# A change to a kernel

A Trainium2 kernel in Tile. Each change is traced through the code before it is run; then its result is given, and at the end why.

## The inputs

From the reference program:

~~~python
D_MODEL = 1024
BATCH = 1
SEQ = 2048
DEPTH = 2
D_MIX = D_MODEL
GLA_HEADS = 4
GLA_DK = 64
GLA_DV = 128
GLA_WIDTH = GLA_HEADS * GLA_DV
GLA_KEY_WIDTH = GLA_HEADS * GLA_DK
GLA_GATE_RANK = 16
GLA_GATE_TEMP = 16.0
GLA_CHUNK = 64
MLA_HEADS = 4
MLA_NOPE = 128
MLA_ROPE = 64
MLA_QK = MLA_NOPE + MLA_ROPE
MLA_DV = 128
MLA_WIDTH = MLA_HEADS * MLA_DV
MLA_Q_RANK = 256
MLA_KV_RANK = 128
ROPE_THETA = 10000.0
Q_BLOCK = 128
EPS = 1e-6
IN_SPLITS = (GLA_KEY_WIDTH, GLA_KEY_WIDTH, GLA_WIDTH, GLA_GATE_RANK, GLA_WIDTH,
             MLA_Q_RANK, MLA_KV_RANK, MLA_ROPE, MLA_WIDTH)
D_IN = sum(IN_SPLITS)
kernel_name = "hymba_gla_mla_hybrid_trunk"
_drawn_inputs = setup_inputs
def setup_inputs(seed: int = 0) -> dict:
    key = jax.random.key(seed)
    ks = jax.random.split(key, 16)
    f32 = jnp.float32
    def w(k, shape, fan_in):
        return jax.random.normal(k, shape, f32) * (fan_in ** -0.5)
    def gain(k, shape):
        return 1.0 + 0.02 * jax.random.normal(k, shape, f32)
    x = jax.random.normal(ks[0], (BATCH, SEQ, D_MODEL), f32)
    offsets = jax.random.randint(ks[1], (BATCH, 1), 0, 1024, dtype=jnp.int32)
    positions = offsets + jnp.arange(SEQ, dtype=jnp.int32)[None, :]
    return {
        "x": x,
        "positions": positions,
        "norm_g": gain(ks[2], (DEPTH, D_MODEL)),
        "w_in": w(ks[3], (DEPTH, D_MODEL, D_IN), D_MODEL),
        "w_gla_gate_up": w(ks[4], (DEPTH, GLA_GATE_RANK, GLA_KEY_WIDTH), GLA_GATE_RANK),
        "b_gla_gate": 0.01 * jax.random.normal(ks[5], (DEPTH, GLA_KEY_WIDTH), f32),
        "gla_norm_g": gain(ks[6], (DEPTH, GLA_DV)),
        "mla_q_norm_g": gain(ks[7], (DEPTH, MLA_Q_RANK)),
        "w_uq": w(ks[8], (DEPTH, MLA_Q_RANK, MLA_HEADS * MLA_QK), MLA_Q_RANK),
        "mla_kv_norm_g": gain(ks[9], (DEPTH, MLA_KV_RANK)),
        "w_ukv": w(ks[10], (DEPTH, MLA_KV_RANK, MLA_HEADS * (MLA_NOPE + MLA_DV)), MLA_KV_RANK),
        "q_head_g": gain(ks[11], (DEPTH, MLA_QK)),
        "k_head_g": gain(ks[12], (DEPTH, MLA_QK)),
        "w_out": w(ks[13], (DEPTH, D_MIX, D_MODEL), D_MIX),
    }
def setup_inputs(seed=0):
    import zlib
    import numpy as np
    out = dict(_drawn_inputs(seed))
    spreads = {}
    factors = {'b_gla_gate': 8.0,
     'gla_norm_g': 4.583,
     'mla_q_norm_g': 8.0,
     'mla_kv_norm_g': 8.0,
     'q_head_g': 8.0,
     'k_head_g': 8.0}
    for name, (base, spread) in spreads.items():
        noise = np.random.default_rng([zlib.crc32(name.encode()), seed]).standard_normal(out[name].shape)
        drawn = base * np.exp(spread * noise) if base else spread * noise
        out[name] = __import__('jax').numpy.asarray(drawn.astype(out[name].dtype))
    for name, factor in factors.items():
        out[name] = (out[name] * factor).astype(out[name].dtype)
    return out
~~~

## The kernel

This version passes the check below. Parts that the changes do not touch are left out, as marked.

~~~python
import math
from contextlib import ExitStack
import numpy as np
import concourse.bass as bass
import concourse.tile as tile
from concourse import mybir
from concourse._compat import with_exitstack
F32 = mybir.dt.float32
F32R = mybir.dt.float32r
I32 = mybir.dt.int32
AF = mybir.ActivationFunctionType
ALU = mybir.AluOpType
AX = mybir.AxisListType
PSUM = bass.MemoryType.PSUM
DRAM = bass.MemoryType.DRAM
P = 128
S = 2048
D = 1024
NT = S // P
KT = D // P
DEPTH = 2
# ... lines 22 to 26 left out
QD = 512
NQD = S // QD
# ... lines 29 to 40 left out
def trunk(ctx: ExitStack, tc: tile.TileContext, x, xT, xt, positions, w_mi, w_qk, w_v, w_gt, w_mg, pk, w3s,
          w_uq, w_ukv, w_out, consts, out):
    nc = tc.nc
    V, A, T, G = nc.vector, nc.scalar, nc.tensor, nc.gpsimd
    def dma(o, i):
        nc.sync.dma_start(out=o, in_=i)
    cp = ctx.enter_context(tc.tile_pool(name="cp", bufs=1))
# ... lines 48 to 50 left out
    dp = ctx.enter_context(tc.tile_pool(name="dp", bufs=1, space=DRAM))
# ... lines 52 to 57 left out
    ones = cp.tile([P, 2], F32, name="ones")
    kpe = cp.tile([P, NT, 64], F32, name="kpe")
    cos = cp.tile([P, NT, 32], F32, name="cos")
    sin = cp.tile([P, NT, 32], F32, name="sin")
    nsin = cp.tile([P, NT, 32], F32, name="nsin")
    v3 = cp.tile([P, NT, 3], F32, name="v3")
# ... lines 64 to 70 stand in the diff
    def unit(shape, dt, name):
        return up.tile(shape, dt, tag="u", name=name)
    def tr(o, i):
        k = i.shape[0]
        T.transpose(o, i, ident[:k, :k])
    def mm3(o, lh, ll, rh, rl, start, stop):
        T.matmul(o, lhsT=lh, rhs=rh, start=start, stop=False)
        T.matmul(o, lhsT=lh, rhs=rl, start=False, stop=False)
        T.matmul(o, lhsT=ll, rhs=rh, start=False, stop=stop)
    def rsq(pool, v, n, y, tag, bufs=2):
        l = pool.tile([P, n], F32, tag=tag + "l", name="rl", bufs=bufs)
        A.activation(out=l, in_=v, func=AF.Ln)
        y0 = pool.tile([P, n], F32, tag=tag + "y", name="ry", bufs=bufs)
        A.activation(out=y0, in_=l, func=AF.Exp, scale=-0.5)
        q = pool.tile([P, n], F32, tag=tag + "q", name="rq", bufs=bufs)
        V.tensor_tensor(out=q, in0=y0, in1=y0, op=ALU.mult)
        V.tensor_tensor(out=q, in0=q, in1=v, op=ALU.mult)
        V.tensor_scalar(out=q, in0=q, scalar1=-0.5, scalar2=1.5, op0=ALU.mult, op1=ALU.add)
        V.tensor_tensor(out=y, in0=y0, in1=q, op=ALU.mult)
    def addeps(v):
        V.tensor_scalar(out=v, in0=v, scalar1=EPS, scalar2=None, op0=ALU.add)
    def logsig(pool, z, n, tag, bufs=2, a=None):
        if a is None:
            a = pool.tile([P, n], F32, tag=tag, name="ls_a", bufs=bufs)
        A.activation(out=a, in_=z, func=AF.Abs)
        A.activation(out=a, in_=a, func=AF.Exp, scale=-1.0)
        A.activation(out=a, in_=a, func=AF.Ln, bias=1.0)
        V.scalar_tensor_tensor(out=a, in0=z, scalar=0.0, in1=a, op0=ALU.min, op1=ALU.subtract)
# ... lines 99 to 106 left out
        V.tensor_scalar(out=m, in0=z, scalar1=r, scalar2=None, op0=ALU.mult)
        logsig(pool, m, 512, tag, a=a)
        A.activation(out=a, in_=a, func=AF.Exp)
        V.tensor_tensor(out=a, in0=m, in1=a, op=ALU.mult)
        return a
    od = [dp.tile([P, 512], F32, name=f"od{t}") for t in range(NT)]
    G.memset(ones, 1.0)
# ... lines 114 to 116 left out
    def rotary(pool, ps):
# ... lines 118 to 121 left out
        V.tensor_tensor(out=ang, in0=pos.unsqueeze(2).broadcast_to([P, NT, 32]),
                        in1=cst[:, C_IF:C_IF + 32].unsqueeze(1).broadcast_to([P, NT, 32]), op=ALU.mult)
        kk = pool.tile([P, NT, 32], F32, tag="osn", name="kk")
        magic = 1.5 * 2.0 ** 23
        V.tensor_scalar(out=kk, in0=ang, scalar1=float(np.float32(1.0 / (2 * math.pi))), scalar2=magic,
                        op0=ALU.mult, op1=ALU.add)
        V.tensor_scalar(out=kk, in0=kk, scalar1=-magic, scalar2=None, op0=ALU.add)
        rest = 2 * math.pi
        for i in range(5):
# ... lines 131 to 135 left out
            V.scalar_tensor_tensor(out=ang, in0=kk, scalar=-c, in1=ang, op0=ALU.mult, op1=ALU.add)
            rest -= c
        lim = 3.1415925
        V.tensor_scalar(out=ang, in0=ang, scalar1=lim, scalar2=-lim, op0=ALU.min, op1=ALU.max)
        V.tensor_scalar(out=kk, in0=ang, scalar1=-1.0, scalar2=None, op0=ALU.mult)
        V.tensor_tensor(out=kk, in0=ang, in1=kk, op=ALU.max)
        V.tensor_scalar(out=kk, in0=kk, scalar1=-1.0, scalar2=math.pi / 2, op0=ALU.mult, op1=ALU.add)
        A.activation(out=cos, in_=kk, func=AF.Sin)
        tc.keep_in_program_order(A.activation(out=sin, in_=ang, func=AF.Sin))
        tc.keep_in_program_order(A.preload_act_table_set("natural_log_exp_and_others"))
        V.tensor_scalar(out=nsin, in0=sin, scalar1=-1.0, scalar2=None, op0=ALU.mult)
    def rope(eng, pool, o, i, n, c, s, ns, tag, u=None):
# ... lines 148 to 155 left out
        eng.tensor_tensor(out=o, in0=u, in1=w, op=ALU.add)
    def layer_g8(l):
        r = smalls[l]
        r["pk"] = lp.tile([P, 142], F32, name="pk")
        dma(r["pk"][:, 0:14], pk[l, :, 0:14])
        r["g8"], r["glag"], r["mqg"], r["mkvg"] = (r["pk"][:, a:b] for a, b in ((0, 8), (8, 9), (9, 11), (11, 12)))
    def layer_small(l):
        r = smalls[l]
        dma(r["pk"][:, 14:142], pk[l, :, 14:142])
# ... lines 165 to 167 left out
        dma(w3, w3s[l])
# ... lines 169 to 175 left out
        def finish():
            sc = 192.0 ** -0.5
            tc.keep_in_program_order(V.tensor_tensor(out=r["gqk"], in0=qk2[:, 0:1], in1=qk2[:, 1:2], op=ALU.mult))
            tc.keep_in_program_order(V.tensor_scalar(out=r["gqk"], in0=r["gqk"], scalar1=sc, scalar2=None, op0=ALU.mult))
            tc.keep_in_program_order(V.tensor_scalar(out=r["gqr"], in0=r["gqr"], scalar1=sc, scalar2=None, op0=ALU.mult))
        r["finish"] = finish
    def wchunk(stage, kk, src, cols, n, name, scale, lo=None, us=None, halves=(0, 1)):
        us, pieces = wpieces(stage, kk, src, cols, n, name, scale, lo, us, halves)
# ... lines 184 to 187 left out
    def wpieces(stage, kk, src, cols, n, name, scale, lo=None, us=None, halves=(0, 1)):
# ... lines 189 to 192 left out
        def load(half, k0):
# ... lines 194 to 198 left out
            if laid:
                dma(st, src[:, half * 4 + k0:half * 4 + k0 + kk, :])
                return
            for c, c_src, w in cols:
                dma(st[:, :, c:c + w], src[r0:r0 + kk * P, c_src:c_src + w].rearrange("(k p) c -> p k c", p=P))
        def split(half, k0):
            st = sts.pop((half, k0))
            hi, ll = us["h", half][:, k0:k0 + kk, :], us["l", half][:, k0:k0 + kk, :]
            if scale[0] == "rows":
                for k in range(kk):
                    g = scale[1][:, half * 4 + k0 + k:half * 4 + k0 + k + 1]
                    if lo is G and (k0 + k) % 2 == 1:
                        G.tensor_scalar(out=st[:, k, :], in0=st[:, k, :], scalar1=g, scalar2=None, op0=ALU.mult)
                        A.activation(out=hi[:, k, :], in_=st[:, k, :], func=AF.Copy)
                        G.tensor_tensor(out=ll[:, k, :], in0=st[:, k, :], in1=hi[:, k, :].bitcast(F32),
                                        op=ALU.subtract)
                        continue
                    A.activation(out=hi[:, k, :], in_=st[:, k, :], func=AF.Copy, scale=g)
                    V.scalar_tensor_tensor(out=ll[:, k, :], in0=st[:, k, :], scalar=g,
                                           in1=hi[:, k, :].bitcast(F32), op0=ALU.mult, op1=ALU.subtract)
            elif half == 0 and lo is V:
                A.activation(out=hi, in_=st, func=AF.Copy, scale=scale[1])
                V.scalar_tensor_tensor(out=ll, in0=st, scalar=scale[1], in1=hi.bitcast(F32),
                                       op0=ALU.mult, op1=ALU.subtract)
            else:
                if half == 0:
                    A.activation(out=st, in_=st, func=AF.Copy, scale=scale[1])
# ... lines 226 to 229 left out
    def split_small(stage, src, n, g, hi, lo):
        sv = stage()[:, 0:n]
        dma(sv, src)
        A.activation(out=hi, in_=sv, func=AF.Copy, scale=g)
        V.scalar_tensor_tensor(out=lo, in0=sv, scalar=g, in1=hi.bitcast(F32), op0=ALU.mult, op1=ALU.subtract)
# ... lines 235 to 257 left out
    def block(o, hT, us, n, ins=None):
        for k in range(KT):
            wh, wl = wk(us, k, n)
            mm3(o[:, 0:n], hT[:, 0, k, :], hT[:, 1, k, :], wh, wl, k == 0, k == KT - 1)
            for f in (ins or {}).get(k, ()):
                f()
    def open_work(st, l):
        wp = st.enter_context(tc.tile_pool(name=f"wp{l}", bufs=2, reuse_waits="tile"))
        pp = st.enter_context(tc.tile_pool(name=f"pp{l}", bufs=1, space=PSUM, reuse_waits="tile"))
        return wp, pp
    def acc(pp, name):
        return pp.tile([P, 512], F32, tag="acc", name=name, bufs=4)
    def gps(pp, shape, name):
        return pp.tile(shape, F32, tag="g", name=name, bufs=3)
    def x_tile(wp, name):
        return wp.tile([P, D], F32, tag="x", name=name, bufs=3)
    def hT_tile(name):
        return hp.tile([P, 2, KT, P], F32R, tag="hT", name=name)
    def x_src(l, t):
        return xt[t] if l == 0 else xd[t // 4][:, t % 4]
    def split_x(xs, hT, half, lo=None):
        ks = slice(half * 4, half * 4 + 4)
        xv = xs.rearrange("p (k c) -> p k c", k=KT)[:, ks, :]
        A.activation(out=hT[:, 0, ks, :], in_=xv, func=AF.Copy)
        (lo or V).tensor_tensor(out=hT[:, 1, ks, :], in0=xv, in1=hT[:, 0, ks, :].bitcast(F32), op=ALU.subtract)
    def norm(pool, v, t, n):
        addeps(v)
        r = pool.tile([P, n], F32, tag=f"xs{n}", name="xs", bufs=1)
        rsq(pool, v, n, r, f"xr{n}", 1)
# ... lines 287 to 298 stand in the diff
        Z = w1.tile([P, 2, 256], F32, name="Z", bufs=1)
        V.memset(lr.bitcast(F32), 0.0)
        V.memset(lr[:, :, 0:3:2, 16:17].bitcast(F32), 1.0)
        V.memset(Z, 0.0)
        lrTs, las, gts, lns, ops, qks, vps, glas = ({} for _ in range(8))
        xs, sss, hTs = {}, {}, dict(hT01)
        def prep_x(t):
            xs[t] = x_tile(wp, "xt")
            for ks in ((slice(0, 512), slice(512, 1024)) if l == 0 and t == 0 else (slice(0, D),)):
                dma(xs[t][:, ks], x_src(l, t).rearrange("p k c -> p (k c)")[:, ks])
        def prep_h(t, half):
            if half == 0:
                hTs[t] = hT_tile("hT")
            split_x(xs[t], hTs[t], half)
        def norm_load(t):
# ... lines 314 to 330 stand in the diff
            V.tensor_scalar(out=lt[:, 0:3:2, 0:16], in0=mi[:, 448:464].unsqueeze(1).broadcast_to([P, 2, 16]),
                            scalar1=r, scalar2=None, op0=ALU.mult)
            V.scalar_tensor_tensor(out=lt[:, 1, 0:16], in0=mi[:, 448:464], scalar=r, in1=lt[:, 0, 0:16].bitcast(F32),
                                   op0=ALU.mult, op1=ALU.subtract)
            v = v3[:, t, :]
            jk = w1.tile([P, 256], F32, tag="jk", name="jk", bufs=1)
            A.activation(out=jk, in_=mi[:, 0:256], func=AF.Square, scale=1.0 / 16.0, accum_out=v[:, 0:1])
            A.activation(out=jk[:, 0:128], in_=mi[:, 256:384], func=AF.Square, scale=128.0 ** -0.5,
                         accum_out=v[:, 1:2])
            A.activation(out=jk[:, 128:192], in_=mi[:, 384:448], func=AF.Square, scale=192.0 ** -0.5,
                         accum_out=v[:, 2:3])
            V.tensor_scalar(out=v, in0=v, scalar1=rt[:, t, 2:3], scalar2=EPS, op0=ALU.mult, op1=ALU.add)
            r2 = w1.tile([P, 2], F32, name="r2")
            rsq(w1, v[:, 0:2], 2, r2, "lr2")
            V.tensor_scalar(out=r2, in0=r2, scalar1=r, scalar2=None, op0=ALU.mult)
            ln = w1.tile([P, 512], F32, tag="vs", name="ln")
# ... lines 347 to 351 left out
        def lat_t(t):
            ps = gps(pp, [P, 4, P], "tp")
            ln = lns.pop(t)
# ... lines 355 to 357 left out
        def gates_a(t):
            ps = gps(pp, [P, 4, P], "tp")
            tr(ps[0:96, 0, :], lr[:, t % 2].rearrange("p a b -> p (a b)").bitcast(F32))
            lrT = w1.tile([96, P], F32R, name="lrT", bufs=1)
            A.activation(out=lrT, in_=ps[0:96, 0, :], func=AF.Copy)
            lrTs[t] = lrT
        def gates_b(t):
            lg = gps(pp, [P, 512], "lg")
            T.matmul(lg[:, 0:256], lhsT=lrTs.pop(t), rhs=sm["w3"], start=True, stop=True)
            la = logsig(w1, lg[:, 0:256], 256, "la", 1)
            lah = w1.tile([P, 2, 256], F32R, name="lah", bufs=1)
# ... lines 369 to 371 left out
        def gates_c(t):
            la, lah = las.pop(t)
            bp = gps(pp, [P, 512], "bp")
            for i in range(2):
                T.matmul(bp[:, 0:256], lhsT=tri_r, rhs=lah[:, i, :], start=(i == 0), stop=(i == 1))
            for p in range(2):
                T.matmul(bp[:, 256 + 2 * p:258 + 2 * p], lhsT=la[:, p * P:(p + 1) * P], rhs=ind,
                         start=True, stop=True)
            ep = w1.tile([P, 256], F32, name="ep", bufs=1)
            en = w1.tile([P, 256], F32, name="en", bufs=1)
            es = w1.tile([P, 2, 2], F32, name="es", bufs=3)
            A.activation(out=ep, in_=bp[:, 0:256], func=AF.Exp)
            A.activation(out=en, in_=bp[:, 0:256], func=AF.Exp, scale=-1.0)
# ... lines 385 to 387 left out
        def gla_b(t, qk):
            ep, en, es = gts.pop(t)
            qkp = w1.tile([P, 512], F32, name="qkp", bufs=1)
# ... lines 391 to 395 left out
            if t > 0:
                dd = w1.tile([P, 2], F32, name="dd")
                V.tensor_tensor(out=dd, in0=es[:, :, 0], in1=e2p[0], op=ALU.mult)
                Tt = w1.tile([P, 2, 256], F32, name="Tt", bufs=1)
# ... lines 400 to 410 left out
        def gla_qT(t):
            qkp, kq = glas[t]["qkp"], glas[t]["kq"]
            ps = gps(pp, [P, 4, P], "tp")
            for j in range(4):
                tr(ps[:, j, :], qkp[:, j * P:(j + 1) * P])
            qkT = w1.tile([P, 4, P], F32, name="qkT", bufs=1)
# ... lines 417 to 422 left out
        def gla_at(t):
            qkT = glas[t]["qkT"]
            am = w1.tile([P, 4, P], F32, name="am", bufs=1)
            ats = [gps(pp, [P, 2, P], "at") for _ in range(2)]
            for p in range(2):
                for r in range(2):
                    rows = slice(r * 64, r * 64 + 64)
                    T.matmul(ats[r][:, p, :], lhsT=qkT[rows, 2 + p, :], rhs=qkT[rows, p, :],
# ... lines 431 to 435 left out
        def gla_v(t, vp):
            vs = w1.tile([P, 512], F32, tag="vs", name="vs")
            A.activation(out=vs, in_=vp, func=AF.Copy, scale=rt[:, t, 0:1])
            vr = wp.tile([P, 2, 512], F32R, tag="stg", name="vr", bufs=3)
            A.activation(out=vr[:, 0, :], in_=vp, func=AF.Copy, scale=rt[:, t, 0:1])
            V.tensor_tensor(out=vr[:, 1, :], in0=vs, in1=vr[:, 0, :].bitcast(F32), op=ALU.subtract)
            glas[t]["vs"], glas[t]["vr"] = vs, vr
        def gla_kv(t):
            Tt, kq, vr = glas[t]["Tt"], glas[t]["kq"], glas[t]["vr"]
            kv = gps(pp, [P, 2, 256], "kv")
# ... lines 446 to 448 left out
            for rows, cols in ((slice(0, 64), slice(0, 128)), (slice(64, 128), slice(128, 256))):
                if t == 0:
                    V.tensor_copy(Z[rows, :, cols], kv[rows, :, cols])
                else:
                    V.tensor_tensor(out=Z[rows, :, cols], in0=kv[rows, :, cols], in1=Tt[rows, :, cols],
                                    op=ALU.add)
        def gla_o(t):
            gl = glas.pop(t)
            Tr, kq, am, vs = gl["Tr"], gl["kq"], gl["am"], gl["vs"]
            op = acc(pp, "op")
            if t > 0:
                for p in range(2):
                    qs, o = slice(p * P, (p + 1) * P), op[:, p * 256:(p + 1) * 256]
                    for i, (a, b) in enumerate(((0, 0), (0, 1), (1, 0))):
                        T.matmul(o, lhsT=kq[:, 2 + a, qs], rhs=Tr[:, b, p, :], start=(p == 0 and i == 0), stop=False,
                                 skip_group_check=True)
            for h in range(HEADS):
                T.matmul(op[:, h * P:(h + 1) * P], lhsT=am[:, h, :], rhs=vs[:, h * P:(h + 1) * P],
                         start=(t == 0 and h == 0), stop=(h == HEADS - 1), skip_group_check=True)
            v4 = w1.tile([P, 4], F32, name="v4")
            jk = w1.tile([P, 256], F32, tag="jk", name="jk", bufs=1)
            for h in range(HEADS):
                A.activation(out=jk[:, 0:128], in_=op[:, h * P:(h + 1) * P], func=AF.Square,
                             scale=128.0 ** -0.5, accum_out=v4[:, h:h + 1])
            addeps(v4)
            r4 = w1.tile([P, 4], F32, name="r4")
            rsq(w1, v4, 4, r4, "r4")
            osn = w1.tile([P, 512], F32, tag="osn", name="osn")
# ... lines 477 to 479 left out
            dma(od[t], osn)
        def tail(t):
            return {3: [lambda: gla_kv(t)], 5: [lambda: gla_o(t)]}
        def go(f, *a):
            return lambda: f(*a)
        def merge(*ds):
            r = {}
            for d in ds:
                for k, v in d.items():
                    r.setdefault(k, []).extend(v)
            return r
        boot = {}
        tri = None
        def pair(p):
            a, b = 2 * p, 2 * p + 1
            more = b + 1 < NT
            bt = [{k[1]: v for k, v in boot.items() if k[0] == i and p == 0} for i in range(4)]
# ... lines 497 to 511 stand in the diff
                tc.keep_in_program_order(V.tensor_copy(pos_f, pos_i))
            if p == 2 and l == 0:
                rotary(w1, gps(pp, [P, 512], "pps"))
            wl = {}
            if not more:
                for which, blks in (("gt", (2, 3)), ("mg", (4, 5))):
                    pc = wi_pieces(l, which, pool_stage(wp, 2)(512))
                    for i, (load, split) in enumerate(pc):
                        wl.setdefault(blks[i // 2], {})[2 + 4 * (i % 2)] = [load, split]
            qk = acc(pp, "qk")
            block(qk, hTs[a], wi["qk"], 512,
                  merge({1: [go(lat_t, a)], 4: [go(gates_c, a)], 5: [go(gates_a, b)]}, bt[2], wl.get(2, {}),
                        {0: [go(prep_x, b + 1)], 2: [go(norm_load, b + 1)] if l == 0 else []} if more else {}))
            gla_b(a, qk)
            vp = acc(pp, "vp")
            block(vp, hTs[a], wi["v"], 512,
                  merge({1: [go(gates_b, b), go(lat_t, b)], 3: [go(gla_qT, a)], 6: [go(gla_at, a)], 7: [go(gates_c, b)]}, bt[3],
                        wl.get(3, {})))
# ... lines 530 to 542 stand in the diff
                xs[0] = x_tile(wp, "xt")
                xh = lambda i: dma(xs[0][:, i * 512:(i + 1) * 512],
                                   xt[0].rearrange("p k c -> p (k c)")[:, i * 512:(i + 1) * 512])
                xh(0)
                layer_g8(0)
                pm = wi_pieces(0, "mi", boot_stage("mi"))
# ... lines 549 to 554 left out
                prep_x(1)
                norm_load(0)
                norm_load(1)
                dma(cst[:, 0:C_MASK], consts[:, 0:C_MASK])
# ... lines 559 to 561 left out
                dma(cst[:, C_MASK:C_KEPT], consts[:, C_MASK:C_KEPT])
                tri = w1.tile([P, P], F32, tag="ss1", name="tri", bufs=1)
                dma(tri, consts[:, C_TRI:C_TOT])
                dma(pos_i, positions.rearrange("a (t p) -> (a t) p", p=P))
                prep_h(0, 0)
                pm[0][1]()
                prep_h(0, 1)
# ... lines 569 to 571 left out
                prep_h(1, 0)
                norm_s(0)
                norm_s(1)
                prep_h(1, 1)
# ... lines 576 to 589 left out
        gt = acc(pp, "gt")
        block(gt, pass2.hT[0], wi["gt"], 512, merge(tail(NT - 1), {0: [go(pass2.prep, l, wp, 1)]}))
        return gt
    class pass2:
        hT = {}
        @staticmethod
        def prep(l, wp, t):
            hf = x_tile(wp, "hf2")
            dma(hf, x_src(l, t).rearrange("p k c -> p (k c)"))
            hT = hT_tile("hT2")
            hv = hf.rearrange("p (k c) -> p k c", k=KT)
# ... lines 601 to 604 left out
        def run(l, wp, pp, w2, gt0, lat):
            sm = smalls[l]
            go = lambda f, *a: (lambda: f(*a))
# ... lines 608 to 614 left out
            gens = Gens(l, w2, lambda name: acc(pp, name).rearrange("p (a b) -> p a b", a=2),
                        lambda: gps(pp, [P, 2, 256], "tp"), alloc_q,
                        lambda: stage("stg")[:, 0, :], 1, lat)
            for b in range(NT // 4):
                ts_ = slice(4 * b, 4 * b + 4)
                rope(G, w2, kpe[:, ts_, :], kpe[:, ts_, :], 4, cos[:, ts_, :], sin[:, ts_, :], nsin[:, ts_, :],
# ... lines 621 to 623 left out
            for k in range(2):
                for c in range(2):
                    cs = slice(c * 384, c * 384 + 384)
                    uqs.append(go(split_small, gens.ast, w_uq[l, k * P:(k + 1) * P, cs], 384, sm["mqg"][:, k:k + 1],
                                  uq[:, 0, k, cs], uq[:, 1, k, cs]))
            qlats = {}
            def qlat(t):
# ... lines 631 to 633 left out
                G.tensor_copy(lh, lat[:, 0:2, tok])
                G.tensor_tensor(out=ll, in0=lat[:, 0:2, tok], in1=lh.bitcast(F32), op=ALU.subtract)
                qlats[t] = lh, ll
            def queries(t):
                lh, ll = qlats.pop(t)
# ... lines 639 to 643 left out
                for c in range(2):
                    qp = (acc(pp, "qp") if c else pp.tile([P, 512], F32, tag="tp", name="qp"))[:, 0:384]
# ... lines 646 to 649 left out
                for h, qp in enumerate(qps):
                    A.activation(out=qs[:, h, :], in_=qp, func=AF.Square, scale=192.0 ** -0.5, accum_out=v4[:, h:h + 1])
                addeps(v4)
                rsq(w2, v4, HEADS, r4, "rq")
                for h, qp in enumerate(qps):
# ... lines 655 to 657 left out
                    else:
                        A.activation(out=qs[:, h, 0:128], in_=qp[:, 0:128], func=AF.Copy, scale=r4[:, h:h + 1])
# ... lines 660 to 675 left out
                ps = gps(pp, [P, 4, P], "tp")
# ... lines 677 to 691 left out
            def at(p, blk, k, f):
                ins.setdefault((p, blk), {}).setdefault(k, []).append(f)
# ... lines 694 to 704 left out
            for p in range(NT // 2):
                a, b = 2 * p, 2 * p + 1
                more = b + 1 < NT
# ... lines 708 to 813 left out
    def phase_b(l, pre, lat):
        sm = smalls[l]
        goff, gratio, slead, slast, vlead, ypos = PACE[l]
        with tc.tile_pool(name=f"bp{l}", bufs=2, reuse_waits="tile") as bpl, \
                tc.tile_pool(name=f"bps{l}", bufs=1, space=PSUM, reuse_waits="tile") as bps:
# ... lines 819 to 822 left out
                        lambda: bps.tile([P, 2, 256], F32, tag="tp", name="tp", bufs=NTP), alloc_q,
# ... lines 824 to 877 left out
            def values(h, g):
# ... lines 879 to 889 left out
                    ps = bps.tile([P, 2, 256], F32, tag="tp", name="tp", bufs=NTP)
# ... lines 891 to 912 left out
                for kp in range(g + 1):
# ... lines 914 to 918 left out
                    for j in range(2):
# ... lines 920 to 925 left out
                        T.matmul(o[:, s], lhsT=vh, rhs=pl[:, j, s], start=False, stop=(last and j == 1))
                    yield 0.64
                    if kp == max(0, g - 2):
                        ps = bps.tile([P, 2, 256], F32, tag="tp", name="tp", bufs=NTP)
# ... lines 930 to 937 left out
                dma(yd[g // 2][:, 4 + h, q0:q0 + QG], yT)
# ... lines 939 to 970 left out
            def gate_rest():
                z = pre.rest
                sg = silu(None, z[:, 0, :], "sg", a=z[:, 1, :])
                dma(gd[NT - 1], sg)
# ... lines 975 to 977 left out
            def wtile():
                return bpl.tile([P, 512], F32, tag="stg", name="stg", bufs=NSTG)
            def load_a11():
                us = wchunk(lambda hf, k0: wtile().unsqueeze(1), 1, w_out[l], [(0, 0, 512)], 512, f"A11{l}",
                            ("gla", sm["glag"]), G, halves=(0,))
                wo["A11"] = us["h", 0], us["l", 0]
            def load_s1():
                hi, lo = wo["S1"] = unit([P, 4, 512], F32R, f"S1h{l}"), unit([P, 4, 512], F32R, f"S1l{l}")
                for k in range(4):
                    t, u = wtile(), wtile()
                    dma(t, w_out[l][k * P:(k + 1) * P, 512:1024])
                    dma(u, w_out[l][512 + k * P:512 + (k + 1) * P, 512:1024])
                    V.scalar_tensor_tensor(out=u, in0=t, scalar=sm["glag"], in1=u, op0=ALU.mult, op1=ALU.add)
                    A.activation(out=hi[:, k, :], in_=u, func=AF.Copy)
                    G.tensor_tensor(out=lo[:, k, :], in0=u, in1=hi[:, k, :].bitcast(F32), op=ALU.subtract)
# ... lines 993 to 995 left out
            for k, (h, g) in enumerate(steps):
# ... lines 997 to 1023 left out
                vg_ = values(h, g)
            load_s1()
            def ypre(i):
                u = unit([P, 2, 2, QD], F32R, f"y{l}{i}")
                for j in range(2):
                    st = bpl.tile([P, 512], F32, tag="stg", name="stg", bufs=NSTG)
                    dma(st, yd[0][:, 2 * i + j, :])
                    A.activation(out=u[:, j, 0, :], in_=st, func=AF.Copy)
                    G.tensor_tensor(out=u[:, j, 1, :], in0=st, in1=u[:, j, 0, :].bitcast(F32), op=ALU.subtract)
# ... lines 1033 to 1037 left out
            yu.append(ypre(1))
            return yu
    def phase_c(l, wc, pp, yu):
        more = l + 1 < DEPTH
        if more:
# ... lines 1043 to 1055 stand in the diff
            return t
        def wput(name, k, t, lo, scale=None):
            hi, ll = W[name][0][:, k, :], W[name][1][:, k, :]
            if scale is None:
                A.activation(out=hi, in_=t, func=AF.Copy)
                lo.tensor_tensor(out=ll, in0=t, in1=hi.bitcast(F32), op=ALU.subtract)
            else:
                A.activation(out=hi, in_=t, func=AF.Copy, scale=scale)
                V.scalar_tensor_tensor(out=ll, in0=t, scalar=scale, in1=hi.bitcast(F32), op0=ALU.mult,
                                       op1=ALU.subtract)
        def wmake(name):
            if name not in W:
                new = (lambda n: wc.tile([P, 4, 512], F32R, tag="wx", name=n, bufs=2)) if name == "A22" else \
                    (lambda n: unit([P, 4, 512], F32R, n))
                W[name] = new(f"{name}h{l}"), new(f"{name}l{l}")
        def n2(k):
            wmake("N2")
# ... lines 1073 to 1075 left out
            V.tensor_tensor(out=t, in0=t, in1=W["S1"][1][:, k, :].bitcast(F32), op=ALU.subtract)
            wput("N2", k, t, G)
        def s3(k):
            wmake("S3")
            t, u = wload(0, k), wload(1, k)
# ... lines 1081 to 1088 stand in the diff
                G.tensor_tensor(out=t, in0=t, in1=W["N2"][part][:, k, :].bitcast(F32), op=ALU.add)
            wput("S4", k, t, G)
        def a22(k):
            wmake("A22")
            wput("A22", k, wload(1, 4 + k), G)
        ra, rb, rc = {}, {}, {}
        def yload(q, half):
            t = hp.tile([P, 4, 512], F32, tag="hT", name="yr")
# ... lines 1097 to 1103 stand in the diff
            A.activation(out=y[:, 0, :], in_=t, func=AF.Copy)
            V.tensor_tensor(out=y[:, 1, :], in0=t, in1=y[:, 0, :].bitcast(F32), op=ALU.subtract)
        def fetch(p, j, k):
            q0, q1 = 2 * p, 2 * p + 1
            name = prods[j]
            if name == "M1" and p > 0:
                cload(p, j, q0, k)
            elif name in ("M6", "M3"):
                cload(p, j, q1, 4 + k)
            elif name == "M2":
                cload(p, j, q0, 4 + k)
        def right(p, j, k):
            name = prods[j]
            tt = lambda o, a, b, op: V.tensor_tensor(out=o, in0=a, in1=b, op=op)
            if name == "M1":
# ... lines 1119 to 1121 left out
                t = rc.pop((p, j, k))
            elif name == "M5":
                t = ra[p][:, k, :]
                tt(t, rb[p][:, k, :], t, ALU.subtract)
            elif name == "M6":
                t, b, c = ra[p][:, k, :], rb[p][:, k, :], rc.pop((p, j, k))
                tt(t, t, c, ALU.subtract)
                tt(b, c, b, ALU.subtract)
            elif name == "M7":
                t = rb[p][:, k, :]
            elif name == "M3":
                t = rc.pop((p, j, k))
            elif name == "M2":
                t, a = rc.pop((p, j, k)), ra[p][:, k, :]
                tt(a, a, t, ALU.add)
# ... lines 1137 to 1188 stand in the diff
        def prep_h(t, half):
            if half == 0:
                hT01[t] = hT_tile("hT")
            ks = slice(half * 4, half * 4 + 4)
# ... lines 1193 to 1206 stand in the diff
                pc = []
                def begin(which=which, pc=pc):
                    width = COLS[which][1]
                    pc.extend(wi_pieces(l + 1, which, lambda half, k0: wtile().unsqueeze(1)[:, :, 0:width], 1, G))
                def piece(i, pc=pc):
                    pc[i][0]()
                    pc[i][1]()
# ... lines 1214 to 1224 stand in the diff
            opload(0, 0, i)
        for k in range(4):
            right(0, 0, k)
# ... lines 1228 to 1234 stand in the diff
                    banks[tag, i] = pp.tile([P, 512], F32, tag=tag, name="co", bufs=4)
            wh, wl = W[left[name]]
# ... lines 1237 to 1244 stand in the diff
                        right(*nxt, 1)
                    elif k < 3:
                        right(*nxt, k + 1)
                    opload(*nxt, k)
                if name == "M4" and p == 0 and k == 0:
                    rb[1], ra[1] = yload(3, 0), yload(2, 0)
                for f in jobs.get((p, j, k), ()):
                    f()
            def mul(i, k):
# ... lines 1254 to 1256 left out
                for a, b, c in ((wh, 0, 0), (wh, 1, 1), (wl, 0, 2)):
                    T.matmul(o, lhsT=a[:, k, cs], rhs=y[:, b, :], start=(fresh and k == 0 and c == 0),
                             stop=(k == 3 and c == 2), skip_group_check=True)
            if nxt:
# ... lines 1261 to 1267 left out
            else:
                for i in range(4):
                    for k in range(4):
                        mul(i, k)
                        if k == 0:
# ... lines 1273 to 1279 stand in the diff
            with tc.tile_pool(name=f"wc{l}", bufs=2, reuse_waits="tile") as wc, \
                    tc.tile_pool(name=f"pc{l}", bufs=1, space=PSUM, reuse_waits="tile") as pc, \
                    tc.manual_schedule(engines=PEO):
                hT01 = phase_c(l - 1, wc, pc, yu)
        if l == DEPTH:
            break
        with tc.tile_pool(name=f"lt{l}", bufs=1, reuse_waits="tile") as ltp:
            lat = ltp.tile([P, 3, S], F32, name="lat")
            with ExitStack() as st:
                wp, pp = open_work(st, l)
                with tc.manual_schedule(engines=PEO):
                    with tc.tile_pool(name=f"w1{l}", bufs=2, reuse_waits="tile") as w1:
                        gt = pass1(l, wp, pp, w1, lat, hT01)
                    with tc.tile_pool(name=f"w2{l}", bufs=2, reuse_waits="tile") as w2:
                        pre = pass2.run(l, wp, pp, w2, gt, lat)
# ... lines 1295 to 1310 left out
def _laid(inputs):
    a = dict(inputs)
    a["xT"] = inputs["x"][0].T
    a["xt"] = np.asarray(inputs["x"][0]).reshape(NT, P, KT, P).transpose(0, 3, 2, 1)
# ... lines 1315 to 1317 left out
    for name, c in groups.items():
        a[name] = w[:, :, c].reshape(DEPTH, KT, P, len(c)).transpose(0, 2, 1, 3)
    by = lambda n, k: np.asarray(inputs[n]).reshape(DEPTH, -1, P)[:, 0:k].transpose(0, 2, 1)
    qg, kg = (np.asarray(inputs[n]) for n in ("q_head_g", "k_head_g"))
    every = lambda v: np.broadcast_to(v[:, None, :], (DEPTH, P, v.shape[1]))
    a["smalls"] = np.concatenate([by("norm_g", 8), by("gla_norm_g", 1), by("mla_q_norm_g", 2), by("mla_kv_norm_g", 1),
                                  qg[:, 0:P, None], kg[:, 0:P, None], every(qg[:, P:]), every(kg[:, P:])], axis=2)
# ... lines 1325 to 1331 left out
def kernel(**inputs):
# ... lines 1333 to 1343 left out
    args.append(nc.dram_tensor("out", (D, S), F32, kind="ExternalOutput").ap())
# ... lines 1345 to 1347 left out
    return np.ascontiguousarray(r.results[0]["out"].T)[None]
~~~

## The check

Each version is built for the chip and then run in the instruction-level simulator with its race detector on. The run must end, and the outputs must be finite and agree with the reference within bounds. A version can fail by a data race, a semaphore race, a deadlock, NaN or inf, wrong values, a read of memory that it has not written, or a refusal by the build. The simulator fills memory that was never written with NaN and refuses most reads of bytes that still belong to an earlier tile. Tile gives a tile its slot at its first write; tiles of one tag take their slots in the order in which the code first writes them, while other ready work may be reordered; a deadlock over slots is found when the kernel is built.

## Change 1, to the kernel above

~~~diff
--- before.py
+++ after.py
@@ -64,7 +64,6 @@
     rt = cp.tile([P, NT, 3], F32, name="rt")
     x0 = xT.rearrange("(k p) s -> p k s", p=P)
     xd = [dp.tile([P, 4, KT, P], F32, name=f"xd{q}") for q in range(NQD)]
-    sd = [dp.tile([P, QD], F32, name=f"sd{q}") for q in range(NQD)]
     gd = [dp.tile([P, 512], F32, name=f"gd{t}") for t in range(NT)]
     yd = [dp.tile([P, KT, QD], F32, name=f"yd{q}") for q in range(NQD)]
     qd = [dp.tile([P, HEADS, 2, 192], F32, name=f"qd{g}") for g in range(NG)]
@@ -287,12 +286,11 @@
         V.tensor_copy(rt[:, t:t + n, 0], r)
         V.tensor_scalar(out=rt[:, t:t + n, 1], in0=r, scalar1=0.125, scalar2=None, op0=ALU.mult)
         V.tensor_tensor(out=rt[:, t:t + n, 2], in0=r, in1=r, op=ALU.mult)
-    def norm4(pool, ps, ss, q):
-        for i in range(4):
-            T.matmul(ps[:, 2 * i:2 * i + 2], lhsT=ss[:, i * P:(i + 1) * P], rhs=ones, start=True, stop=True)
-        v = pool.tile([P, 4], F32, tag="xv", name="xv")
-        V.tensor_scalar(out=v, in0=ps[:, 0:8:2], scalar1=1.0 / D, scalar2=None, op0=ALU.mult)
-        norm(pool, v, 4 * q, 4)
+    def norm1(pool, ps, ss, t):
+        T.matmul(ps[:, 0:2], lhsT=ss, rhs=ones, start=True, stop=True)
+        v = pool.tile([P, 1], F32, tag="xv", name="xv")
+        V.tensor_copy(v, ps[:, 0:1])
+        norm(pool, v, t, 1)
     def pass1(l, wp, pp, w1, lat, hT01):
         sm = smalls[l]
         lr = w1.tile([P, 2, 3, 32], F32R, name="lr", bufs=1)
@@ -314,17 +312,20 @@
             sss[t] = x_tile(wp, "xn") if t == 1 else w1.tile([P, D], F32, tag="xn", name="xn", bufs=1)
             dma(sss[t], x[t * P:(t + 1) * P, :])
         def norm_s(t):
+            if l > 0:
+                sq = w1.tile([P, D], F32, tag="xn", name="xn", bufs=1)
+                A.activation(out=sq, in_=xs[t], func=AF.Square, scale=1.0 / 32.0)
+                sss[t] = w1.tile([P, P], F32, tag="ss", name="ss", bufs=1)
+                V.tensor_reduce(out=sss[t], in_=sq.rearrange("p (k c) -> p c k", k=KT), axis=AX.X, op=ALU.add)
+                return
             if t % 2 == 0:
                 sss["v"] = w1.tile([P, 2], F32, tag="xv", name="xv")
             xn, v = sss.pop(t), sss["v"]
             A.activation(out=xn, in_=xn, func=AF.Square, scale=1.0 / 32.0, accum_out=v[:, t % 2:t % 2 + 1])
             if t % 2:
                 norm(w1, v, t - 1, 2)
-        def load_s(q):
-            sss[q] = w1.tile([P, QD], F32, tag="ss", name="ss", bufs=1)
-            dma(sss[q], sd[q])
-        def norm_q(q):
-            norm4(w1, pp.tile([P, 8], F32, tag="tp", name="tp"), sss.pop(q), q)
+        def norm_m(t):
+            norm1(w1, pp.tile([P, 8], F32, tag="tp", name="tp"), sss.pop(t), t)
         def lat_chain(t, mi):
             lt = lr[:, t % 2]
             r = rt[:, t, 0:1]
@@ -497,15 +498,13 @@
             mi = acc(pp, "mi")
             block(mi, hTs[a], wi["mi"], 464,
                   merge(bt[0], tail(a - 1) if p else {}, {0: [go(prep_h, b, 0)], 2: [go(prep_h, b, 1)]} if p else {},
-                        {}))
+                        {4: [go(norm_m, b)]} if l > 0 and p else {}))
             lat_chain(a, mi)
             if p == 0:
                 sm["finish_w3"]()
                 if l == 0:
                     A.activation(out=tri_r, in_=tri, func=AF.Copy)
             mi = acc(pp, "mi")
-            if l > 0 and p % 2 == 1 and more:
-                load_s(p // 2 + 1)
             block(mi, hTs[b], wi["mi"], 464, merge({3 if p else 5: [go(gates_a, a)], 6 if p else 7: [go(gates_b, a)]}, bt[1]))
             lat_chain(b, mi)
             if p == 1 and l == 0:
@@ -530,13 +529,13 @@
             gla_v(a, vp)
             qk = acc(pp, "qk")
             block(qk, hTs[b], wi["qk"], 512,
-                  merge(tail(a), {0: [go(prep_x, b + 2)], 3: [go(norm_s, b + 1), go(norm_load, b + 2)] if l == 0 else [], 6: [go(prep_h, b + 1, 0)]} if more
+                  merge(tail(a), {0: [go(prep_x, b + 2)], 3: [go(norm_s, b + 1)] + [go(norm_load, b + 2)] * (l == 0), 6: [go(prep_h, b + 1, 0)]} if more
                         else {0: [go(pass2.prep, l, wp, 0)]}, wl.get(4, {})))
             gla_b(b, qk)
             vp = acc(pp, "vp")
             block(vp, hTs[b], wi["v"], 512,
                   merge({3: [go(gla_qT, b)], 6: [go(gla_at, b)]},
-                        {0: [go(prep_h, b + 1, 1)], 4: [go(norm_s, b + 2)] if l == 0 else [go(norm_q, p // 2 + 1)] if p % 2 else []} if more else {}, wl.get(5, {})))
+                        {0: [go(prep_h, b + 1, 1)], 3: [go(norm_m, b + 1)] * (l > 0), 4: [go(norm_s, b + 2)]} if more else {}, wl.get(5, {})))
             gla_v(b, vp)
         with tc.manual_schedule(engines=BOOT):
             if l == 0:
@@ -1043,13 +1042,13 @@
             layer_g8(l + 1)
             layer_small(l + 1)
         g = smalls[l]["glag"]
-        hT01, ac = {}, {}
+        hT01 = {}
         rh, ops, banks = {}, {}, {}
-        prods = ["M1", "M5", "M6", "M7", "M3", "M2", "M4"]
+        prods = ["M1", "M5", "M6", "M3", "M7", "M2", "M4"]
         left = {"M1": "A11", "M5": "S1", "M6": "N2", "M7": "S3", "M3": "S4", "M2": "A12", "M4": "A22"}
         W = wo
         def wtile():
-            return wc.tile([P, 512], F32, tag="ws", name="ws", bufs=6)
+            return wc.tile([P, 512], F32, tag="ws", name="ws", bufs=4)
         def wload(c, r):
             t = wtile()
             dma(t, w_out[l][r * P:(r + 1) * P, c * 512:(c + 1) * 512])
@@ -1081,8 +1080,8 @@
             G.tensor_tensor(out=t, in0=t, in1=u, op=ALU.subtract)
             wput("S3", k, t, None, g)
         def s4(k):
+            wmake("S4")
             wmake("A12")
-            wmake("S4")
             t = wload(0, 4 + k)
             wput("A12", k, t, G)
             for part in range(2):
@@ -1097,7 +1096,7 @@
             dma(t, yd[q][:, 4 * half:4 * half + 4, :])
             return t
         def cload(p, j, q, k):
-            t = rc[p, j, k % 4] = wc.tile([P, 512], F32, tag="rc", name="rc", bufs=4)
+            t = rc[p, j, k % 4] = wc.tile([P, 512], F32, tag="rc", name="rc", bufs=3)
             dma(t, yd[q][:, k, :])
         def rput(p, j, k, t):
             y = rh[p, j, k] = wc.tile([P, 2, QD], F32R, tag="y", name="y", bufs=6)
@@ -1137,52 +1136,34 @@
             else:
                 t = ra[p][:, k, :]
             rput(p, j, k, t)
-        sc = {(n, i): dp.tile([P, QD], F32, name=f"sc{n}{i}") for n in ("M1", "M5", "M6") for i in range(4)} \
-            if l == 0 else kept[0]
-        kept[0] = sc
         def place(p, name, i):
             q0, q1 = 2 * p, 2 * p + 1
             return {"M1": (q0, i), "M5": (q1, 4 + i), "M6": (q1, i), "M7": (q1, 4 + i), "M3": (q1, i),
                     "M2": (q0, i), "M4": (q0, 4 + i)}[name]
         adds = {"M7": "M5", "M3": "M6", "M2": "M1"}
+        homes = {"M1": "s1", "M5": "s5", "M6": "s2", "M4": "s5"}
         def opload(p, j, i):
             name = prods[j]
+            if name in adds:
+                return
             q, m = place(p, name, i)
-            t = ops[p, j, i] = wc.tile([P, QD], F32, tag="xc", name="xc", bufs=7)
-            if name in adds:
-                dma(t, sc[adds[name], i])
-            elif l == 0:
+            t = ops[p, name, i] = wc.tile([P, QD], F32, tag=homes[name], name="xc", bufs=4)
+            if l == 0:
                 dma(t, x0[:, m, q * QD:(q + 1) * QD])
             else:
                 dma(t.rearrange("p (a c) -> p a c", a=4), xd[q][:, :, m, :])
         def evict(p, j, i, ps):
             name = prods[j]
             q, m = place(p, name, i)
-            t = ops.pop((p, j, i))
+            t = ops[p, adds.get(name, name), i]
             V.tensor_tensor(out=t, in0=ps, in1=t, op=ALU.add)
-            if (name, i) in sc:
-                dma(sc[name, i], t)
+            if name in adds.values():
                 return
-            if not more:
+            if more:
+                dma(xd[q][:, :, m, :], t.rearrange("p (a c) -> p a c", a=4))
+            else:
                 dma(out[m * P:(m + 1) * P, q * QD:(q + 1) * QD], t)
-                return
-            dma(xd[q][:, :, m, :], t.rearrange("p (a c) -> p a c", a=4))
-            n = ac.setdefault(q, [0, None])
-            n[0] += 1
-            if n[0] == 1:
-                n[1] = wc.tile([P, QD], F32, tag="ac", name="ac", bufs=1)
-                A.activation(out=n[1], in_=t, func=AF.Square)
-                return
-            sq = wc.tile([P, QD], F32, tag="sq", name="sq", bufs=1)
-            A.activation(out=sq, in_=t, func=AF.Square)
-            G.tensor_tensor(out=n[1], in0=n[1], in1=sq, op=ALU.add)
-            if n[0] == KT:
-                dma(sd[q], n[1])
-        def norm0():
-            ss = wc.tile([P, QD], F32, tag="xc", name="ss", bufs=7)
-            dma(ss, sd[0])
-            norm4(wc, pp.tile([P, 512], F32, tag="cb", name="co", bufs=4), ss, 0)
-        xs = {}
+        xs, sss = {}, {}
         def prep_x(t, half):
             xs[t, half] = wtile()
             dma(xs[t, half].rearrange("p (k c) -> p k c", k=4), x_src(l + 1, t)[:, half * 4:half * 4 + 4, :])
@@ -1193,14 +1174,21 @@
             xv = xs.pop((t, half)).rearrange("p (k c) -> p k c", k=4)
             A.activation(out=hT01[t][:, 0, ks, :], in_=xv, func=AF.Copy)
             V.tensor_tensor(out=hT01[t][:, 1, ks, :], in0=xv, in1=hT01[t][:, 0, ks, :].bitcast(F32), op=ALU.subtract)
+            sq = wtile()
+            A.activation(out=sq.rearrange("p (k c) -> p k c", k=4), in_=xv, func=AF.Square, scale=1.0 / 32.0)
+            if half == 0:
+                sss[t] = wc.tile([P, 512], F32, tag="rc", name="ss", bufs=3)[:, 0:2 * P].rearrange("p (a c) -> p a c", a=2)
+            V.tensor_reduce(out=sss[t][:, half, :], in_=sq.rearrange("p (k c) -> p c k", k=4), axis=AX.X, op=ALU.add)
+            if half:
+                V.tensor_tensor(out=sss[t][:, 0, :], in0=sss[t][:, 0, :], in1=sss[t][:, 1, :], op=ALU.add)
         go = lambda f, *a: (lambda: f(*a))
         jobs = {}
         def at(p, j, k, *fs):
             jobs.setdefault((p, j, k), []).extend(fs)
         for k in range(4):
             at(0, 0, k, go(n2, k))
-            at(0, 1 + k // 2, k % 2 * 2, go(s3, k))
-            at(0, 2 + k // 2, k % 2 * 2 + 1, go(s4, k))
+            at(0, 1 + k // 2, k % 2 * 2, go(s4, k))
+            at(0, 2 + k // 2, k % 2 * 2 + 1, go(s3, k))
             at(0, 4, k, go(a22, k))
         if more:
             for n, which in enumerate(("mi", "qk")):
@@ -1214,11 +1202,11 @@
                 at(1, 2 + 2 * n, 0, begin)
                 for i in range(8):
                     at(1, 2 + 2 * n + i // 4, i % 4, go(piece, i))
+            at(1, 5, 3, go(prep_x, 0, 0), go(prep_x, 0, 1))
+            at(1, 6, 0, go(prep_x, 1, 0), go(prep_x, 1, 1))
             for t in range(2):
-                for half in range(2):
-                    at(1, 5, 3, go(prep_x, t, half))
-                    at(1, 6, 1 + t, go(prep_h, t, half))
-            at(1, 6, 0, norm0)
+                at(1, 6, 1 + t, go(prep_h, t, 0), go(prep_h, t, 1))
+                at(1, 6, 3, lambda t=t: norm1(wc, pp.tile([P, 512], F32, tag="ca", name="co", bufs=4), sss[t][:, 0, :], t))
         seq = [(p, j) for p in range(2) for j in range(7)]
         ra[0], rb[0] = yload(0, 0), yload(1, 0)
         for i in range(4):
@@ -1228,7 +1216,7 @@
         for n, (p, j) in enumerate(seq):
             name = prods[j]
             nxt = seq[n + 1] if n + 1 < len(seq) else None
-            tag = "cb" if name in ("M5", "M3", "M2") else "ca"
+            tag = ("ca", "cb")[(name in ("M5", "M3", "M2")) ^ p]
             fresh = name in ("M1", "M5", "M2")
             for i in range(4):
                 if fresh:
@@ -1237,8 +1225,6 @@
             def step(k):
                 if nxt:
                     if k == 0:
-                        if nxt == (1, 1):
-                            pass
                         for kk in range(4):
                             fetch(*nxt, kk)
                         right(*nxt, 0)
@@ -1273,7 +1259,6 @@
                             step(i)
                     evict(p, j, i, banks[tag, i])
         return hT01
-    kept = [None]
     hT01 = {}
     for l in range(DEPTH + 1):
         if l > 0:
~~~

### Trace

1. Hunks in order.
- `sd` (DRAM) removed.
- `norm4` becomes `norm1`: matmul into `ps[:, 0:2]`, `xv` [P,1], `norm(..., t, 1)`.
- `norm_s` gains an `l > 0` branch: tags `xn`, `ss` [P,P], Square of `xs[t]`, `tensor_reduce`.
- `load_s` and `norm_q` are replaced by `norm_m` (PSUM tag `tp`).
- `pair`: `norm_m(b)` at k=4 of the first `mi` block, `load_s` dropped, `norm_s(b+1)`, `norm_m(b+1)`, `norm_s(b+2)` active for l>0.
- `phase_c`: M3 and M7 swapped in `prods`, `ws` 6→4, `wmake` order swapped, `rc` 4→3.
- `sc`, `xc`, `ac`, `sq`, `norm0` removed; operand tiles move to tags `s1`, `s5`, `s2` (4 bufs each) and stay in SBUF.
- `prep_h` in `phase_c` adds a `ws` tile `sq` and an `rc` tile `ss`.
- `s4` and `s3` jobs swapped; `prep_x` split over two steps; `norm1` on PSUM tag `ca`.
- PSUM tag flipped by `p`; a `pass` and `kept` removed.

2. Is the new norm numerically right? `xs[t]` holds [feature p, (k, token c)]. Square with scale 1/32 gives x²/1024. The view "p (k c) -> p c k" with `AX.X` sums over k, giving `ss[p, c]`. `lhsT=ss, rhs=ones` sums over p and gives one value per token partition, the mean square over D. The dropped `1.0 / D` is thus replaced. In `phase_c` the two halves are summed into `[:, 0, :]`. All operands are fp32, the matmul writes PSUM, and VectorE reads one PSUM input. The arithmetic holds.

3. Is every `rt[:, t]` written before `lat_chain(t)` in layer 1? Tiles 0 and 1 come from the two `norm1` jobs at (1,6,3). In pair p=0: `norm_s(2)` runs at k=3 of qk(b), `norm_m(2)` at k=3 of v(b), `norm_s(3)` at k=4. In pair 1 (a=2, b=3), `norm_m(3)` runs at k=4 of the first `mi` block, before `lat_chain(3)`. In p=7, `more` is false and `norm_m(15)` consumes the `sss[15]` of p=6. `ss` with one buffer alternates write and pop. `xs[b+1]` is loaded at qk(a) k=0 and `xs[b+2]` at qk(b) k=0, both ahead of their `norm_s`. All sixteen tiles are covered.

4. Does the new product order keep the right operands? The sequence on `ra`/`rb`, with q0 halves Y1,Y2 and q1 halves Y3,Y4: M5 sets ra=Y3−Y1; M6 sets ra=Y3−Y1−Y4 and rb=Y4−Y3. M3 uses only `rc`; M7 uses rb; M2 adds Y2 to ra; M4 uses ra. M3 and M7 touch disjoint operands, so the swap is neutral there.

5. Does it keep the PSUM sums? Before, p=0 gave ca: M1(fresh), M6, M7, M4, and cb: M5(fresh), M3, M2(fresh). Each tag keeps its order, because M3 is on cb and M7 on ca. For p=1 the flip gives M1→cb, M5→ca, M6→cb, M3→ca, M7→cb, M2→ca, M4→cb, again consistent. Each fresh allocation of four banks follows the evicts of the last product on that tag. The job at (1,6,3) takes two `ca` tiles while M4 runs on cb; M2's ca banks were evicted at the end of j=5. Eight banks suffice.

6. Are the weights built before use? S4 is needed at j=3: `s4` runs at (0,1,0), (0,1,2), (0,2,0), (0,2,2), and reads N2, built at j=0. S3 is needed at j=4: its last part is at (0,3,3). A12 is needed at j=5, A22 at j=6. The order is satisfied. The `up` pool's buffer count is left out.

7. Do the SBUF operand homes rotate? `s1`: M1(p0) is released after M2's evict and DMA at j=5, and M1(p1) loads during j=6. `s2`: M6 is released at M3 (j=3). `s5`: M5 loads during j=0, is released at M7's evicts (j=4), and M4 loads during j=5. M5(p1) loads during (1,0), after M4(p0) evicts. Net SBUF is about +5 tiles of operands, −2 `ws`, −1 `rc`, −2 for `ac` and `sq`, so there is no growth.

8. Does `rc` survive with 3 buffers? `fetch` loads four tiles at k=0. The fourth waits for the release of the first, whose readers come from `right(*nxt, 0)`, depending only on the first load. Later, `ss` for t=0 and t=1 take two slots after M2's `rc` tiles are consumed. No cycle forms on this tag.

9. Does `ws` survive with 4 buffers at the end of `phase_c(0)`? First writes in code order, with `mi` pieces at j=2,3 and `qk` pieces at j=4,5:
- (1,5,3): piece 7 of `qk`, then X00, X01 from `prep_x(0, ·)`.
- (1,6,0): X10, X11 from `prep_x(1, ·)`.
- (1,6,1): `prep_h(0,0)` writes `sq` S00; `prep_h(0,1)` writes S01.
- (1,6,2): S10, S11.
The weight pieces release once split, so X00, X01, X10, X11 fill all four slots, as they did within six before.

10. What does S00 need? Its first write is `A.activation(out=sq..., in_=xv, func=AF.Square, ...)` with `xv` = X00. It needs a free `ws` slot. The candidates:
- X00 is released only after all its accessors, and this Square is one of them.
- X01 is read by the Square into S01, a tile of the same tag written after S00.
- X10 and X11 are read by the Squares into S10 and S11, later still.
Every held slot is freed only by an instruction that itself waits for a slot, at or behind S00.

11. Can reordering break the cycle? If X11's DMA were delayed, S00 could take the fourth slot. Tiles of one tag are first written in code order, and X11 is written at (1,6,0), before S00 at (1,6,1). Moving `prep_x(1, ·)` by one step still leaves it ahead of `prep_h(0, 0)`. The DMA of X11 needs only `xd[0]`, complete since p=0, and a slot from a finished piece, so it succeeds. Five tiles must be live in four slots, and the cycle of step 10 is closed on every schedule.

12. Remaining places. The removed `sd`/`sc` DMAs take away only DRAM round-trip waits; the in-place add in `evict` is tracked on the SBUF tile. In pass 1, `xs[t]` gains one ScalarE reader next to `split_x`; with three `x` slots, `xs[b+1]` and `xs[b+2]` fit, subject to `pass2.prep`, which runs only when `more` is false. Tag `xn` keeps its shape [P, D].

13. Weighing. Values, PSUM accumulation and the tags `rc`, `s1`, `s2`, `s5`, `ca` close. The `ws` tag does not: X00, X01, X10, X11 hold all four slots while S00 waits for one. This occurs in `phase_c(0)`, where `more` is true, and a slot deadlock is found at build time, ahead of any simulated fault. The forecast is a deadlock reported when the kernel is built.

Verdict before the run: it deadlocks (chance of passing: 5 in 100).

### Result

The version deadlocked.

~~~text
DeadlockException: Deadlock detected!
Tile ws_13344 (needed by I-13345, InstActivation from kernel.py::1178) is waiting for a slot of tag 'ws' (without tag= or offset=, a tile's tag is its name) of pool 'wc1' (bufs=4); all of that tag's slots are held by ws_13299, ws_13301, ws_13323, ws_13325.
If the tiles on a line above must be live at the same time, raise bufs= for their tag or give some of them another tag.
  line 1330, in kernel: with tile.TileContext(nc, schedule_with_timeline_sim=True) as tc:
~~~

## Trying a fix

Steps 9 to 11 found it: ws_13344 is S00, first written by I-13345, and ws_13299, ws_13301, ws_13323 and ws_13325 are X00, X01, X10 and X11 in the four slots of pool wc1. The repair squares each half in place, after its last other reader.

~~~diff
--- before.py
+++ after.py
@@ -1172,9 +1172,9 @@
                 hT01[t] = hT_tile("hT")
             ks = slice(half * 4, half * 4 + 4)
-            xv = xs.pop((t, half)).rearrange("p (k c) -> p k c", k=4)
+            sq = xs.pop((t, half))
+            xv = sq.rearrange("p (k c) -> p k c", k=4)
             A.activation(out=hT01[t][:, 0, ks, :], in_=xv, func=AF.Copy)
             V.tensor_tensor(out=hT01[t][:, 1, ks, :], in0=xv, in1=hT01[t][:, 0, ks, :].bitcast(F32), op=ALU.subtract)
-            sq = wtile()
-            A.activation(out=sq.rearrange("p (k c) -> p k c", k=4), in_=xv, func=AF.Square, scale=1.0 / 32.0)
+            A.activation(out=xv, in_=xv, func=AF.Square, scale=1.0 / 32.0)
             if half == 0:
                 sss[t] = wc.tile([P, 512], F32, tag="rc", name="ss", bufs=3)[:, 0:2 * P].rearrange("p (a c) -> p a c", a=2)
~~~

The four halves then fit in the four `ws` slots, and no square asks for a fifth. The Copy and the subtract read x before the Square overwrites it, and the reduction reads the squares afterwards. No buffer is added. The new wait of ScalarE for the subtract closes no cycle, since the subtract needs only the Copy. What remains is a second fault hidden by the first, in the `ca` tiles or the pass 1 norm. Chance of passing: 85 in 100.

The patched version passed the check.

The run confirms that four `ws` slots suffice and that nothing hidden behind the deadlock fails the check; the patched version was not run on a chip. The patch cures the fault: no square takes a slot of its own. It gives up one overlap, because the Square on ScalarE now waits for VectorE's subtract as well. All other parts of the change stay, though no run tested any of them alone.

## Why change 1 failed

The rule that decides the case comes from the check's description and the message: a tile takes its slot at its first write, tiles of one tag are first written in code order, and a slot stays held until the tile's last access is done. An instruction that reads one tile and first writes another of the same tag needs both slots at once. Before the change `bufs=6` left two slots beside the four `prep_x` tiles, and `prep_h` took no `ws` tile.

On a chip. The build stops while the instructions are being ordered, so no program exists and nothing reaches a chip.

The trace in hindsight. Steps 9 to 11 decided it. Step 7 counts correctly: operands go from 7 to 12 tiles (+5), `ws` −2, `rc` −1, and `ac` and `sq` −2, so the sum is 0; the patched version adds no buffer to it. That sum is for the pools of `phase_c` only. Step 12 says that `xn` keeps its shape, but by the printed lines layer 1 did not use this tag before, so its `w1` pool gains a [P, D] tile while `ss` shrinks to [P, P]; the patched version still builds. Step 12 is also too narrow on `pass2.prep`, which is called once more in the `gt` block after the last pair. Step 8 is wrong that the readers of the first `rc` tile depend only on its load: `rput` also needs a slot of tag `y`, and M6 also reads `ra` and `rb`. Its conclusion stands, since the patched version builds with three `rc` buffers. Step 6 rested on the left-out buffer count of `up`, and step 12 on left-out lines of `pass2.prep`. The patched version keeps those parts, and the reordered products, PSUM tags and operand homes, so in the simulator those doubts close.

To carry over. When a change lowers `bufs` of a tag or adds a scratch tile to it, list the tag's first writes in code order. For each new tile, count the tiles written earlier whose last access cannot come before the new tile's first write, including an input of the same tag that the same instruction reads; that count plus one must fit in `bufs`. A tile that other work can release first only delays the write.
